# A change to a kernel

A Trainium2 kernel in raw Bass. Each change is traced through the code before it is run; then its result is given, and at the end why.

## The inputs

From the reference program:

~~~python
D_MODEL = 1024
BATCH = 1
SEQ = 1024
DEPTH = 2
N_EVEN = (DEPTH + 1) // 2
N_ODD = DEPTH // 2
LRU_WIDTH = 512
LRU_BLOCKS = 8
LRU_BLOCK = LRU_WIDTH // LRU_BLOCKS
LRU_CONV = 4
LRU_C = 8.0
MLA_HEADS = 8
Q_LORA = 256
KV_LORA = 128
QK_NOPE = 64
QK_ROPE = 32
V_HEAD = 64
ROPE_THETA = 10000.0
Q_BLOCK = 128
EVEN_IN = 2 * LRU_WIDTH + Q_LORA + KV_LORA + QK_ROPE
EVEN_MIX = LRU_WIDTH + MLA_HEADS * V_HEAD
M_HEADS = 4
M_QK = 128
M_V = 256
M_CHUNK = 64
GATE_CAP = 15.0
ODD_IN = 2 * M_HEADS * M_QK + 2 * M_HEADS * M_V + 2 * M_HEADS
ODD_MIX = M_HEADS * M_V
D_FF = 2816
FFN_CONV = 3
EPS = 1e-6
kernel_name = "hybrid_rglru_mla_mlstm_convffn"
~~~

The reference program's inputs, by name, type and shape:

~~~text
x: float32 [1, 1024, 1024]
positions: int32 [1, 1024]
e_norm_g: float32 [1, 1024]
e_w_in: float32 [1, 1024, 1440]
e_lru_conv_w: float32 [1, 4, 512]
e_lru_conv_b: float32 [1, 512]
e_lru_w_a: float32 [1, 8, 64, 64]
e_lru_b_a: float32 [1, 8, 64]
e_lru_w_x: float32 [1, 8, 64, 64]
e_lru_b_x: float32 [1, 8, 64]
e_lru_lambda: float32 [1, 512]
e_q_norm_g: float32 [1, 256]
e_w_qb: float32 [1, 256, 768]
e_kv_norm_g: float32 [1, 128]
e_w_kvb: float32 [1, 128, 1024]
e_w_out: float32 [1, 1024, 1024]
o_norm_g: float32 [1, 1024]
o_w_in: float32 [1, 1024, 3080]
o_b_igate: float32 [1, 4]
o_b_fgate: float32 [1, 4]
o_out_norm_g: float32 [1, 1024]
o_w_out: float32 [1, 1024, 1024]
f_norm_g: float32 [2, 1024]
f_w_up: float32 [2, 1024, 5632]
f_conv_w: float32 [2, 3, 5632]
f_conv_b: float32 [2, 5632]
f_w_down: float32 [2, 2816, 1024]
final_norm_g: float32 [1024]
~~~

## The kernel

This version passes the check below. Parts that the changes do not touch are left out, as marked.

~~~python
from contextlib import ExitStack
import numpy as np
import concourse.bass as bass
from concourse import mybir
ALU = mybir.AluOpType
ACT = mybir.ActivationFunctionType
F32 = mybir.dt.float32
F32R = mybir.dt.float32r
I32 = mybir.dt.int32
AX_X = mybir.AxisListType.X
P = 128
D = 1024
S = 1024
HALF = 512
KT = D // P
TT = S // P
EPS = 1e-6
LRU_W = 512
LRU_T = LRU_W // P
# ... lines 20 to 22 left out
NOPE, ROPE, VH = 64, 32, 64
QK = NOPE + ROPE
# ... lines 25 to 27 left out
GATE_CAP = 15.0
D_FF = 2816
FT = D_FF // P
FG = FT // 2
RING = 4
STAGE = 2
# ... lines 34 to 40 left out
TILES = T_FFN1 + 3 * FT
_cols = {}
# ... lines 43 to 46 left out
    _cols[_name] = _n
    _n += _w
NPAR = _n
C_ID, C_ONE, C_TRI, C_MASKQ, C_MASKS, C_ROPE = 0, P, 2 * P, 3 * P, 4 * P, 5 * P
NCON = 5 * P + 8
# ... lines 52 to 60 left out
        self.eng, self.sem, self.n, self.shift = eng, sem, 0, 0
    def link(self, ins):
        ins.then_inc(self.sem, 1)
        self.n += 1
        self.eng.wait_ge(self.sem, self.shift + self.n)
# ... lines 66 to 71 left out
    def enter(self, i, per):
        self.shift, self.start, self.per = i * per, self.n, per
    def leave(self, count):
        assert self.n - self.start == self.per, (self.n - self.start, self.per)
        self.n += self.per * (count - 1)
        self.shift = 0
def build(nc, wt, xt, pos, par, con, wqb, wkvb, wlru, wg, spill, out):
    with ExitStack() as ctx:
# ... lines 80 to 82 left out
        def sem(name):
            if name not in sems:
                sems[name] = ctx.enter_context(nc.semaphore(name))
            return sems[name]
# ... lines 87 to 89 left out
        KB = 1024
        def at(name, off, shape, dt=F32):
            size = int(np.prod(shape[1:])) * 4
            assert off + size <= room, (name, off, size, room)
            return nc.alloc_sbuf_tensor_at(name, shape, dt, offset=base + off)
        stage = at("stage", 0, [P, STAGE, 1024])
        whi = at("whi", 8 * KB, [P, RING, 1024], F32R)
        wlo = at("wlo", 24 * KB, [P, RING, 1024], F32R)
        ahi = at("ahi", 40 * KB, [P, KT, S], F32R)
        alo = at("alo", 72 * KB, [P, KT, S], F32R)
        c0 = 104 * KB
        cons = at("cons", c0, [P, NCON])
        c0 += NCON * 4
        pars = at("pars", c0, [P, NPAR])
        c0 += -(-NPAR * 4 // 32) * 32
        small = at("small", c0, [P, 96])
# ... lines 106 to 108 left out
        sq = at("sq", nw, [P, 2, S])
        xnf = at("xnf", nw + 8 * KB, [P, 2, S])
        acc = at("acc", nw + 16 * KB, [P, S])
        diag = at("diag", nw + 16 * KB, [P, S])
        sqb = at("sqb", sh, [P, 2, S])
        diagb = at("diagb", sh + 8 * KB, [P, S])
        hT = at("hT", sh, [P, KT, S])
        lr = at("lr", nw, [P, S])
        li = at("li", nw + 4 * KB, [P, S])
        lg = at("lg", nw + 8 * KB, [P, S])
        ls = at("ls", nw + 12 * KB, [P, S])
        lc = at("lc", nw + 16 * KB, [P, S])
        ylru = at("ylru", sh + 16 * KB, [P, LRU_T, S])
        xrp = at("xrp", sh + 32 * KB, [P, S + 3])
        xc = at("xc", sh + 36 * KB + 32, [P, S])
# ... lines 124 to 129 left out
        rt1 = at("rt1", sh + 32 * KB, [P, S])
        rt2 = at("rt2", sh + 36 * KB + 32, [P, S])
        x0 = sh + 41 * KB
        lat = at("lat", x0, [P, 3, S])
        posi = at("posi", x0, [P, S], I32)
        kpe = at("kpe", x0 + 12 * KB, [P, S])
        tab = at("tab", x0 + 16 * KB, [P, S])
        wqb_s = at("wqb_s", x0 + 20 * KB, [P, 2, 1024])
        wlru_s = at("wlru_s", x0 + 20 * KB, [P, LRU_T, 2 * P])
# ... lines 139 to 144 stand in the diff
        upv = at("upv", sh + 52 * KB + 32, [P, S + 2])
        cvg = at("cvg", sh + 56 * KB + 64, [P, S])
        cvv = at("cvv", sh + 60 * KB + 64, [P, S])
        vaug = at("vaug", sh, [P, TT, MH, MVA])
# ... lines 149 to 151 left out
        sigo = at("sigo", q1, [P, 2, HALF])
# ... lines 153 to 185 left out
        lcoef, lexp = small[:, 20:24], small[:, 80:84]
# ... lines 187 to 197 left out
        def pcol(name, i, n=1):
            return pars[:, _cols[name] + i:_cols[name] + i + n]
        ps = psum("ps", [P, 8, HALF])
        halves = [slice(s * HALF, (s + 1) * HALF) for s in range(2)]
        w_landed = [sem(f"w_landed{n}") for n in range(STAGE)]
        w_hi, w_ready, w_used = sem("w_hi"), sem("w_ready"), sem("w_used")
        x_in = [sem(f"x_in{k}") for k in range(KT)]
        x_second = [sem(f"x_second{k}") for k in range(KT)]
        half_done = sem("half_done")
# ... lines 207 to 226 stand in the diff
            for s in range(2):
                for k in range(KT):
                    sp.wait_ge(sem("fin_ready"), s * KT + k + 1)
                    sp.dma_start(out[k * P:(k + 1) * P, halves[s]], hT[:, k, halves[s]]
                                 ).then_inc(sem("out_done"), 16)
            sp.wait_ge(sem("out_done"), 16 * 2 * KT)
        @block.gpsimd
        def _(pool):
            def split(r, landed, hi_count, used):
                slot, st = r % RING, r % STAGE
                pool.wait_ge(w_landed[st], landed)
                if used is not None:
# ... lines 239 to 268 stand in the diff
        norms = ["n0", "nk", "nq", "F0n", "n1", "F1n", "nf"]
        small_norms = {"nk": 1, "nq": 2}
        norm_banks = {"n0": (6, 7), "nk": (0, 1), "nq": (4, 5), "F0n": (6, 7), "n1": (1, 4), "F1n": (6, 7),
                      "nf": (1, 4)}
        tile_by_tile = ("nk", "nq", "F0n", "F1n")
        def units(name):
            tiles = small_norms.get(name, KT)
            if name in tile_by_tile:
                return [(k, s) for k in range(tiles) for s in range(2)]
            return [(k, s) for s in range(2) for k in range(tiles)]
        def nbase(name, kind):
            before = norms[:norms.index(name)]
            wide = [n for n in before if n not in small_norms]
            return {"sq": sum(len(units(n)) for n in before), "acc": 2 * (KT - 2) * len(wide),
                    "half": 2 * len(before), "piece": 2 * KT * len(wide)}[kind]
# ... lines 284 to 287 left out
        def pe_sums(pe, name, s, squares):
            bank = norm_banks[name][s]
            def add(src, first, last):
                for c in range(4):
                    mm = nc.tensor.matmul(ps[:, bank, c:c + 1], src[:, (4 * s + c) * P:(4 * s + c + 1) * P], one_col,
                                          start=first and c == 0, stop=last, skip_group_check=True)
                return mm
            if name in small_norms:
                for k in range(small_norms[name]):
                    pe.wait_ge(sem("norm_sq"), sq_count(name, k, s))
                    mm = add(squares[:, k, :], k == 0, k == small_norms[name] - 1)
            else:
                pe.wait_ge(sem("norm_acc"), acc_count(name, KT - 2, s))
                add(acc, True, False)
                pe.wait_ge(sem("norm_sq"), sq_count(name, KT - 1, s))
                mm = add(squares[:, (KT - 1) % 2, :], False, True)
            mm.then_inc(sem("norm_mean"), 1)
        def pe_spread(pe, name, s, dg):
            pe.wait_ge(sem("norm_diag"), nbase(name, "half") + s + 1)
            nc.tensor.matmul(ps[:, norm_banks[name][s], :], ones, dg[:, halves[s]],
                             start=True, stop=True).then_inc(sem("norm_bc"), 1)
        def act_square(act, name, k, s, src, squares):
            scale = float(small_norms.get(name, KT)) ** -0.5 * float(P) ** -0.5
            if k >= 2:
                act.wait_ge(sem("norm_acc"), acc_count(name, max(1, k - 2), s))
            nc.scalar.activation(squares[:, k % 2, halves[s]], src[:, halves[s]], ACT.Square,
                                 scale=scale).then_inc(sem("norm_sq"), 1)
        def act_std(act, name, s):
            act.wait_ge(sem("norm_mean"), nbase(name, "half") + s + 1)
            nc.scalar.activation(std[:, 4 * s:4 * s + 4], ps[:, norm_banks[name][s], 0:4], ACT.Sqrt,
                                 bias=eps).then_inc(sem("norm_std"), 1)
        def act_squares(act, name, ready, std_at=None):
            for n, (k, s) in enumerate(units(name)):
                ready(k, s)
                act_square(act, name, k, s, hT[:, k, :], sq)
                if n == std_at:
                    act_std(act, name, 0)
        def act_round(act, name, std_0=False):
            if std_0:
                act_std(act, name, 0)
            for n in range(2 * KT):
                if n == 1:
                    act_std(act, name, 1)
                act.wait_ge(sem("norm_xn"), nbase(name, "piece") + n + 1)
                nc.scalar.copy(ahi[:, n % KT, halves[n // KT]], xnf[:, n % 2, 0:HALF]
                               ).then_inc(sem("norm_hi"), 1)
        def dve_accumulate(dve, name, k, s):
            dve.wait_ge(sem("norm_sq"), sq_count(name, k, s))
            if k >= 2:
                dve.wait_ge(sem("norm_acc"), acc_count(name, k - 1, s))
            nc.vector.tensor_tensor(acc[:, halves[s]], (sq[:, 0, :] if k == 1 else acc)[:, halves[s]],
                                    sq[:, k % 2, halves[s]], ALU.add).then_inc(sem("norm_acc"), 1)
        def dve_diagonal(dve, ch, name, s, dg):
            dve.wait_ge(sem("norm_std"), nbase(name, "half") + s + 1)
            ch.link(nc.vector.reciprocal(rstd[:, 4 * s:4 * s + 4], std[:, 4 * s:4 * s + 4]))
            nc.vector.tensor_tensor(dg[:, halves[s]].rearrange("p (c t) -> p c t", c=4),
                                    ident.unsqueeze(1).to_broadcast([P, 4, P]),
                                    rstd[:, 4 * s:4 * s + 4].unsqueeze(2).to_broadcast([P, 4, P]),
                                    ALU.mult).then_inc(sem("norm_diag"), 1)
# ... lines 347 to 350 left out
                dve.wait_ge(sem("norm_hi"), nbase(name, "piece") + n + 1)
                nc.vector.tensor_tensor(alo[:, k, tok], xnf[:, n % 2, 0:HALF], ahi[:, k, tok].bitcast(F32),
                                        ALU.subtract).then_inc(sem("norm_ready"), 1)
            for n, (k, tok) in enumerate(work):
                if n % KT == 0:
                    dve.wait_ge(sem("norm_bc"), nbase(name, "half") + n // KT + 1)
                if n >= 2:
                    lo(n - 2)
                    dve.wait_ge(sem("norm_ready"), nbase(name, "piece") + n - 1)
                nc.vector.scalar_tensor_tensor(out=xnf[:, n % 2, 0:HALF], in0=hT[:, k, tok], scalar=pcol(gain, k),
                                               in1=ps[:, norm_banks[name][n // KT], :], op0=ALU.mult,
                                               op1=ALU.mult).then_inc(sem("norm_xn"), 1)
# ... lines 363 to 366 left out
        def spread_banks(bank):
            return ps[:, bank:bank + 2, :].rearrange("p a b -> p (a b)")
        def product3(bank, wcols, slot, rhs_k, k_first, k_last, tok):
            hi, lo = whi[:, slot, wcols], wlo[:, slot, wcols]
            nc.tensor.matmul(bank, hi, rhs_k[0][:, tok], start=k_first, stop=False)
            nc.tensor.matmul(bank, hi, rhs_k[1][:, tok], start=False, stop=False)
            return nc.tensor.matmul(bank, lo, rhs_k[0][:, tok], start=False, stop=k_last)
        def m_tile(pe, t, slot, banks, evac=None, xn=None):
            pe.wait_ge(w_ready, t + 1)
            for s in range(2):
                if evac is not None:
                    evac(s)
                for k in range(KT):
                    if xn is not None:
                        xn(k, s)
                    mm = product3(ps[:, banks[s], :], slice(k * P, (k + 1) * P), slot,
                                  (ahi[:, k, :], alo[:, k, :]), k == 0, k == KT - 1,
                                  halves[s])
                mm.then_inc(half_done if s == 0 else w_used, 1)
# ... lines 386 to 391 left out
                    pe.wait_ge(sem("norm_ready"), nbase(name, "piece") + s * KT + k + 1)
# ... lines 393 to 490 left out
                def w(i):
                    return pars[:, bass.ds(n * 8 + (col + gv * 4 + i), 1)]
# ... lines 493 to 577 left out
        def dve_out(dve, ch, L, t0, x_count, next_norm):
            hb = half_base(t0)
            for m in range(KT):
                dve.wait_ge(x_in[m], x_count)
                for s in range(2):
                    if s == 0:
                        dve.wait_ge(half_done, hb + m + 1)
                    else:
                        dve.wait_ge(w_used, t0 + m + 1)
                    h = hT[:, m, s * HALF:(s + 1) * HALF]
                    nc.vector.tensor_tensor(h, h, ps[:, 2 * (m % 2) + s, :], ALU.add).then_inc(sem(L + "res"), 1)
                    if m >= 2:
                        dve_accumulate(dve, next_norm, m - 1, s)
# ... lines 591 to 643 stand in the diff
                if part == 0:
                    pe.wait_ge(sem("wh_in"), h * 3 + 3)
                if bank == 0 and not (isinstance(h, int) and h == 0):
                    pe.wait_ge(sem("proj_read"), h * 4 + part)
                s = part % 2
                tok = halves[s]
                if part < 2:
                    for k in range(2):
                        mm = nc.tensor.matmul(ps[:, bank, :], wh[:, par, k * P:(k + 1) * P], lat[:, k, tok],
                                              start=(k == 0), stop=(k == 1))
                else:
                    mm = nc.tensor.matmul(ps[0:NOPE, bank, :], wh[:, par, 2 * P:2 * P + NOPE], lat[:, 2, tok],
                                          start=True, stop=True)
                mm.then_inc(sem("proj"), 1)
            def scores(h, par, k, step):
# ... lines 659 to 662 left out
                    pe.wait_ge(sem("probs"), step)
                b = 1 + 2 * (k % 2)
                n = (qt + 1) * P
                for a in range(0, n, HALF):
                    w = min(HALF, n - a)
                    mm = nc.tensor.matmul(ps[:, b + a // HALF, 0:w], qh[0:QK, par, qt * P:(qt + 1) * P],
                                          kh[0:QK, par, a:a + w], start=True, stop=True)
                mm.then_inc(sem("scores"), 1)
            def transpose(k, step, grp):
                pe.wait_ge(sem("probs"), step + 2)
                for n, (a, w) in enumerate(groups_of(order[k])):
                    pe.wait_ge(sem("pt_read"), grp + n + 1)
                    for kb in range(a, a + w):
                        mm = nc.tensor.transpose(ps[:, 5 + (group_parity[k] + n) % 2, (kb - a) * P:(kb - a + 1) * P],
# ... lines 677 to 679 left out
                pe.wait_ge(sem("o_read"), step + 1)
# ... lines 681 to 692 left out
                pe.wait_ge(sem("o_read"), (p * 16 + (8 + done + 1)) + 1)
# ... lines 694 to 696 left out
                    pe.wait_ge(sem("y_read"), p * 3 + n + 1)
                for b in range(blocks):
                    mm = nc.tensor.transpose(ps[:, 0, b * P:(b + 1) * P], opair[:, first + b, :], ident)
                mm.then_inc(sem("yt"), 1)
# ... lines 701 to 710 left out
                        pe.wait_ge(sem("y_read"), p * 3 + 1)
# ... lines 712 to 728 left out
            pe.wait_ge(sem("y_read"), len(turns) * (HEADS // 2) + 1)
# ... lines 730 to 845 left out
            def chunk_turn(c, blocks):
                for b in blocks:
# ... lines 848 to 851 left out
                    for i in range(4):
                        h, e = 2 * b + i // 2, i % 2
                        mm = nc.tensor.transpose(ps[:, 7, i * P:(i + 1) * P], mhn[:, h, e * P:(e + 1) * P], ident)
# ... lines 855 to 868 left out
            for s in range(2):
                pe_sums(pe, "F1n", s, sq)
            pe_spread(pe, "F1n", 0, diag)
            pe_mlp(pe, "F1", T_FFN1, "nf")
            pe_spread(pe, "nf", 1, diag)
# ... lines 874 to 941 stand in the diff
                    act_square(act, "nq", k, s, lat[:, k, :], sqb)
            for s in range(2):
# ... lines 944 to 950 stand in the diff
                nc.scalar.copy(vtok[:, c, :], ps[:, 2 + c % 2, :]).then_inc(sem("v_read"), 1)
            act.wait_ge(sem("wb_in"), 32)
            def head_weights(h, par):
                if not isinstance(h, int) or h >= 2:
                    act.wait_ge(sem("proj"), h * 4 - 4)
                for n in range(2):
                    nc.scalar.copy(wh[:, par, n * P:(n + 1) * P],
                                   wqb_s[:, n, bass.ds(h * P, P)]).then_inc(sem("wh_in"), 1)
                nc.scalar.copy(wh[:, par, 2 * P:3 * P], wkvb_s[:, bass.ds(h * P, P)]).then_inc(sem("wh_in"), 1)
            def nope(h, par, part, bank=0):
                s = part % 2
                tok = halves[s]
                act.wait_ge(sem("proj"), h * 4 + (part + 1))
                if part < 2:
                    nc.scalar.mul(qh[0:NOPE, par, tok], ps[0:NOPE, bank, :], QK_SCALE).then_inc(sem("q_nope"), 1)
                else:
                    nc.scalar.copy(kh[0:NOPE, par, tok], ps[0:NOPE, bank, :]).then_inc(sem("proj_read"), 1)
# ... lines 968 to 973 left out
                                     accum_out=rsum[:, k % 4:k % 4 + 1]).then_inc(sem("probs"), 1)
# ... lines 975 to 980 left out
            def y_hi(p, n):
                _, first, blocks = turns[n]
                act.wait_ge(sem("yt"), (p * 3 + (n + 1)) + 1)
# ... lines 984 to 986 left out
            def head_pair(p, last=False):
                for i in range(16):
# ... lines 989 to 992 left out
                    for n, (slot, _, _) in enumerate(turns):
                        if par == 1 and k == min(slot + 1, 7):
                            y_hi(p, n)
                    if k < 4 and not (last and par == 1):
                        nope(p * 2 + par + 1, 1 - par, k)
# ... lines 998 to 1004 stand in the diff
                nope(0, 0, part, first_banks[part])
            exps(0, 0)
            with act.Fori(0, HEADS // 2 - 1) as p:
                head_pair(p)
            head_pair(HEADS // 2 - 1, last=True)
            act.wait_ge(sem("o"), 8 * HEADS + 2)
            for k in range(KT):
                act.dma_start(hT[:, k, :], xt[k * P:(k + 1) * P, :]).then_inc(x_in[k], 16)
            act_squares(act, "F0n", lambda k, s: act.wait_ge(sem("L0res"), 2 * k + s + 5))
            act_round(act, "F0n", std_0=True)
            act_mlp(act, ch, "F0", T_FFN0)
            last_added = 2 * KT * (FG - 1) + 4
            act_squares(act, "n1", lambda k, s: act.wait_ge(sem("F0added"), last_added + KT * s + k + 1), KT + 5)
            act.dma_start(spill, hT[:, :, :].rearrange("p a b -> p (a b)")).then_inc(sem("spilled"), 16)
# ... lines 1019 to 1021 left out
            nc.scalar.copy(wghi[:], wgs[:]).then_inc(sem("wg_hi"), 1)
# ... lines 1023 to 1094 left out
            for m in range(KT):
                for s in range(2):
# ... lines 1097 to 1099 left out
                    else:
                        act.wait_ge(w_used, T_L1_O + m + 1)
                    if n >= 2:
                        act.wait_ge(sem("y_gated"), n - 1)
                    nc.scalar.activation(sigo[:, s, :], ps[:, 2 * (m % 2) + s, :],
                                         ACT.Sigmoid).then_inc(sem("sigo"), 1)
            act.wait_ge(w_used, T_L1_OUT)
            for m in range(KT):
                act.wait_ge(sem("y_gated"), 2 * m + 2)
                nc.scalar.copy(ahi[:, m, :].rearrange("p (c t) -> p c t", c=TT),
                               vaug[:, :, m // 2, (m % 2) * P:(m % 2 + 1) * P]).then_inc(sem("L1hi"), 1)
            act.wait_ge(sem("L1mix"), KT)
            for k in range(KT):
                act.dma_start(hT[:, k, :], spill[:, k * S:(k + 1) * S]).then_inc(x_in[k], 16)
            act_squares(act, "F1n", lambda k, s: act.wait_ge(sem("L1res"), 2 * k + s + 5))
            act_round(act, "F1n", std_0=True)
            act_mlp(act, ch, "F1", T_FFN1)
            act_squares(act, "nf", lambda k, s: act.wait_ge(sem("F1added"), last_added + KT * s + k + 1), KT + 5)
            act_std(act, "nf", 1)
# ... lines 1119 to 1132 stand in the diff
            ch.link(nc.vector.tensor_tensor(l1, l1, l2, ALU.mult))
            ch.link(nc.vector.tensor_tensor(l2, l1, l1, ALU.mult))
            ch.link(nc.vector.tensor_scalar(l3, l2, 1.0 / 17, 1.0 / 15, ALU.mult, ALU.add))
            for n in (13, 11, 9, 7, 5, 3, 1):
                ch.link(nc.vector.tensor_tensor(l3, l3, l2, ALU.mult))
                ch.link(nc.vector.tensor_scalar(l3, l3, 1.0 / n, None, ALU.add))
            ch.link(nc.vector.tensor_tensor(l3, l3, l1, ALU.mult))
            ch.link(nc.vector.tensor_scalar(l0, lam, -1.0, 0.0, ALU.mult, ALU.max))
            ch.link(nc.vector.tensor_scalar(l3, l3, 8.0, None, ALU.mult))
# ... lines 1142 to 1181 stand in the diff
            dve.wait_ge(sem("norm_bc"), nbase("nk", "half") + 2)
# ... lines 1183 to 1197 stand in the diff
                                               in1=spread_banks(4), op0=ALU.mult, op1=ALU.mult
                                               ).then_inc(sem("q_normed"), 1)
            for j in range(LRU_T):
                dve.wait_ge(sem("lru_hi"), j + 1)
                nc.vector.tensor_tensor(alo[:, j, :], ylru[:, j, :], ahi[:, j, :].bitcast(F32),
                                        ALU.subtract).then_inc(sem("lru_split"), 1)
            dve.wait_ge(sem("kpe_ready"), 1)
            dve.wait_ge(sem("lru_split"), LRU_T)
            for par in range(2):
                nc.vector.tensor_copy(kh[a32, par, :], kpe[a32, :]).then_inc(sem("kpe_in"), 1)
            def rotate(h, par, part, bank=0):
                tok = slice(part * HALF, (part + 1) * HALF)
                dve.wait_ge(sem("q_nope"), h * 2 + (part + 1))
# ... lines 1211 to 1222 left out
                    dve.wait_ge(sem("probs"), step)
# ... lines 1224 to 1227 left out
                dve.wait_ge(sem("probs"), step + 2)
# ... lines 1229 to 1231 left out
                    dve.wait_ge(sem("yt"), p * 3 + 1)
                nc.vector.tensor_scalar(opair[:, order[k], par * VH:(par + 1) * VH],
                                        ps[:, 7, 0:VH],
                                        rinv[:, k % 2:k % 2 + 1], None, ALU.mult).then_inc(sem("o_read"), 1)
# ... lines 1236 to 1242 left out
                                        ).then_inc(sem("y_read"), 1)
# ... lines 1244 to 1395 left out
                dve.wait_ge(sem("norm_bc"), nbase("nf", "half") + s + 1)
# ... lines 1397 to 1427 left out
    half = ROPE // 2
# ... lines 1429 to 1462 left out
    par = np.zeros((P, NPAR), np.float32)
# ... lines 1464 to 1473 left out
    lru = [a["e_lru_conv_w"][0, n] for n in range(4)] + [a["e_lru_conv_b"][0], a["e_lru_b_a"][0].reshape(-1),
                                                        a["e_lru_b_x"][0].reshape(-1), a["e_lru_lambda"][0]]
# ... lines 1476 to 1481 left out
    con = np.zeros((P, NCON), np.float32)
# ... lines 1483 to 1495 left out
    pos = np.ascontiguousarray(np.broadcast_to(a["positions"][0][None, :], (P, S)))
# ... lines 1497 to 1506 left out
~~~

## The check

Each version is built for the chip and then run in the instruction-level simulator with its race detector on. The run must end, and the outputs must be finite and agree with the reference within bounds. A version can fail by a data race, a semaphore race, a deadlock, NaN or inf, wrong values, a read of memory that it has not written, or a refusal by the build. The simulator fills memory that was never written with NaN and refuses most reads of bytes that still belong to an earlier tile. The race detector takes semaphore waits and drains, with what follows from them, as order. Queue order serves between TensorE's matmuls and transposes, except in the row-tile case below; on another engine it does not order a compute instruction's write after an earlier compute instruction's read, whatever the distance. It also counts as data races, when nothing orders them, two engines on one PSUM bank and 32-partition quadrant, reads included; two matmuls from different row tiles of one tiling mode into one bank and quadrant; and two Pool instructions in which different Q7 cores both read or both write the same 16 partitions, the cores being counted from each operand's start partition. A wait on an engine's compute instruction covers its earlier compute instructions. Most reads of SBUF or PSUM bytes last written under another tensor's name are refused, padding included.

## Change 1, to the kernel above

~~~diff
--- before.py
+++ after.py
@@ -139,6 +139,7 @@
         wlfix = at("wlfix", x0 + 24 * KB, [P, 2, 2 * P])
         wkvb_s = at("wkvb_s", x0 + 28 * KB, [P, 1024])
         wh = at("wh", x0 + 32 * KB, [P, 2, 3 * P])
+        rbc = at("rbc", x0 + 32 * KB, [P, S])
         hid_hi = at("hid_hi", sh + 32 * KB, [P, 2, S], F32R)
         hid_lo = at("hid_lo", sh + 40 * KB, [P, 2, S], F32R)
         upg = at("upg", sh + 48 * KB, [P, S + 2])
@@ -207,20 +208,19 @@
         block = ctx.enter_context(nc.Block())
         @block.sync
         def _(sp):
-            sp.dma_start(cons[:], con).then_inc(sem("const_in"), 16)
-            sp.dma_start(pars[:], par).then_inc(sem("const_in"), 16)
+            sp.dma_start(pars[:], par).then_inc(sem("pars_in"), 16)
             def load(t, n, round_):
                 if n is not None:
                     sp.wait_ge(w_ready, n)
                 sp.dma_start(stage[:, round_, :], wt[bass.ds(t * P, P), :]).then_inc(w_landed[round_], 16)
+            load(0, None, 0)
             for s in range(2):
                 for k in range(KT):
                     sp.dma_start(hT[:, k, halves[s]], xt[k * P:(k + 1) * P, halves[s]]
                                  ).then_inc((x_in, x_second)[s][k], 16)
-                if s == 0:
-                    for t in range(STAGE):
-                        load(t, None, t)
-                    sp.dma_start(posi[64:128, :], pos[64:128, :]).then_inc(sem("pos_in"), 16)
+                    if s == 0 and k == 3:
+                        load(1, None, 1)
+            sp.dma_start(posi[64:128, :], pos[64:128, :]).then_inc(sem("pos_in"), 16)
             with sp.Fori(1, TILES // STAGE) as i:
                 for r in range(STAGE):
                     load(i * STAGE + r, (i - 1) * STAGE + r + 1, r)
@@ -239,30 +239,38 @@
                     pool.wait_ge(w_used, used)
                 nc.gpsimd.tensor_tensor(whi[:, slot, :], stage[:, st, :], one_col.to_broadcast([P, 1024]),
                                         ALU.mult).then_inc(w_hi, 1)
+                rest(r, hi_count)
+            def rest(r, hi_count):
+                slot, st = r % RING, r % STAGE
                 pool.wait_ge(w_hi, hi_count)
                 nc.gpsimd.tensor_tensor(wlo[:, slot, :], stage[:, st, :], whi[:, slot, :].bitcast(F32),
                                         ALU.subtract).then_inc(w_ready, 1)
-            pool.wait_ge(sem("const_in"), 32)
             for r in range(RING):
-                split(r, 16 * (r // STAGE + 1), r + 1, None)
+                rest(r, r + 1)
             ch = Chain(pool, sem("pool_chain"))
             rows = slice(64, 128)
             pool.wait_ge(w_ready, RING)
+            pool.wait_ge(sem("const_in"), 16)
             pool.wait_ge(sem("pos_in"), 16)
             posf, ang, turns_part = lat[rows, 2, :], lat[rows, 1, :], lat[rows, 0, :]
             def rc(n):
                 return cons[rows, C_ROPE + n:C_ROPE + n + 1]
+            def subtract_turns(part):
+                ch.link(nc.gpsimd.tensor_scalar(turns_part, posf, -part, None, ALU.mult))
+                ch.link(nc.gpsimd.tensor_tensor(ang, ang, turns_part, ALU.add))
             ch.link(nc.gpsimd.tensor_copy(posf, posi[rows, :]))
             ch.link(nc.gpsimd.tensor_scalar(ang, posf, rc(0), None, ALU.mult))
             ch.link(nc.gpsimd.tensor_scalar(posf, ang, 1.0 / TWO_PI, rc(1), ALU.mult, ALU.add))
             ch.link(nc.gpsimd.tensor_scalar(posf, posf, MAGIC, MAGIC, ALU.add, ALU.subtract))
+            for r in range(RING):
+                split(r, (RING // STAGE + r // STAGE + 1) * 16, RING + r + 1, r + 1)
+            pool.wait_ge(w_ready, 2 * RING)
             for part in (RED1, RED2, RED3):
-                ch.link(nc.gpsimd.tensor_scalar(turns_part, posf, -part, None, ALU.mult))
-                ch.link(nc.gpsimd.tensor_tensor(ang, ang, turns_part, ALU.add))
+                subtract_turns(part)
             ch.link(nc.gpsimd.tensor_scalar(ang, ang, rc(2), SIN_MAX, ALU.add, ALU.min))
             nc.gpsimd.tensor_scalar(ang, ang, -SIN_MAX, None, ALU.max).then_inc(sem("angles"), 1)
             pool.wait_ge(sem("angles"), 1)
-            with pool.Fori(1, TILES // RING) as i:
+            with pool.Fori(2, TILES // RING) as i:
                 for r in range(RING):
                     split(r, (i * (RING // STAGE) + r // STAGE + 1) * 16, i * RING + r + 1,
                           (i - 1) * RING + r + 1)
@@ -591,53 +599,67 @@
             dve_diagonal(dve, ch, next_norm, 0, diag)
         @block.tensor
         def _(pe):
-            for name in ("lru_pre", "yt"):
-                pe.sem_inc(sem(name), 1)
+            pe.sem_inc(sem("yt"), 1)
             pe.sem_inc(sem("o"), 2)
-            pe.wait_ge(sem("const_in"), 32)
-            pe_sums(pe, "n0", 0, sq)
-            pe_spread(pe, "n0", 0, diag)
-            pe_sums(pe, "n0", 1, sq)
-            pe_spread(pe, "n0", 1, diag)
-            with pe.Fori(0, LRU_T // 2) as i:
-                for jj in range(2):
-                    j = i * 2 + jj
-                    t = i * 4 + 2 * jj
-                    m_tile(pe, t, 2 * jj, (0, 1), lambda s: pe.wait_ge(sem("xr_read"), j * 2 + 1),
-                           lambda k, s: pe.wait_ge(sem("norm_ready"), s * KT + k + 1))
-                    m_tile(pe, t + 1, 2 * jj + 1, (2, 3), lambda s: pe.wait_ge(sem("gelu"), j + 1))
-                    pe.wait_ge(sem("xc_ready"), j + 2)
-                    pe.wait_ge(sem("wlfix_in"), j + 1)
-                    pe.wait_ge(sem("lru_r"), j + 1)
-                    pe.wait_ge(sem("lru_i"), j + 1)
-                    for g in range(2):
-                        for s in range(2):
-                            nc.tensor.matmul(ps[:, 4 + 2 * g + s, :], wlfix[:, jj, g * P:(g + 1) * P],
-                                             xc[:, s * HALF:(s + 1) * HALF], start=True, stop=True
-                                             ).then_inc(sem("lru_pre"), 1)
+            def raw_tiles():
+                pe.wait_ge(w_ready, 2)
+                for s in range(2):
+                    for k in range(KT):
+                        if s == 1 and k == 2:
+                            pe_sums(pe, "n0", 0, sq)
+                        if s == 1 and k == 6:
+                            pe_spread(pe, "n0", 0, diag)
+                        pe.wait_ge(sem("norm_ready"), s * KT + k + 1)
+                        for n in range(2):
+                            mm = product3(ps[:, 2 * n + s, :], slice(k * P, (k + 1) * P), n,
+                                          (ahi[:, k, :], alo[:, k, :]), k == 0, k == KT - 1, halves[s])
+                            if k == KT - 1:
+                                mm.then_inc(half_done if s == 0 else w_used, 1)
+                pe_sums(pe, "n0", 1, sq)
+                pe_spread(pe, "n0", 1, diag)
+            def lru_gates(j):
+                pe.wait_ge(sem("xc_ready"), j + 1)
+                pe.wait_ge(sem("wlfix_in"), j + 1)
+                if j == 0:
+                    pe.wait_ge(sem("rbc_in"), 2)
+                else:
+                    pe.wait_ge(sem("lru_r"), j)
+                    pe.wait_ge(sem("lru_i"), j)
+                for g in range(2):
+                    for s in range(2):
+                        nc.tensor.matmul(ps[:, 4 + 2 * g + s, :], wlfix[:, j % 2, g * P:(g + 1) * P],
+                                         xc[:, s * HALF:(s + 1) * HALF], start=True, stop=True
+                                         ).then_inc(sem("lru_pre"), 1)
+            pe.wait_ge(sem("const_in"), 16)
+            raw_tiles()
+            for j in range(1, LRU_T):
+                m_tile(pe, 2 * j, 2 * j % RING, (0, 1), lambda s: pe.wait_ge(sem("xr_out"), 2 * j + s - 1))
+                lru_gates(j - 1)
+                m_tile(pe, 2 * j + 1, (2 * j + 1) % RING, (2, 3), lambda s: pe.wait_ge(sem("gt_out"), j))
             t = 2 * LRU_T
-            pe.wait_ge(sem("xr_read"), 2 * LRU_T + 1)
-            m_tile(pe, t, t % RING, (0, 1))
-            pe.wait_ge(sem("gelu"), LRU_T + 1)
-            m_tile(pe, t + 1, (t + 1) % RING, (2, 3))
+            m_tile(pe, t, t % RING, (0, 1), lambda s: pe.wait_ge(sem("xr_out"), 2 * LRU_T + s - 1))
+            lru_gates(LRU_T - 1)
+            m_tile(pe, t + 1, (t + 1) % RING, (2, 3), lambda s: pe.wait_ge(sem("gt_out"), LRU_T))
             for s in range(2):
                 pe_sums(pe, "nk", s, sqb)
             for s in range(2):
                 pe_spread(pe, "nk", s, diagb)
-            pe.wait_ge(sem("lru_r"), LRU_T + 1)
+            pe.wait_ge(sem("lru_r"), LRU_T)
             m_tile(pe, t + 2, (t + 2) % RING, (4, 5))
-            pe.wait_ge(sem("lru_i"), LRU_T + 1)
+            pe.wait_ge(sem("lru_i"), LRU_T)
             m_tile(pe, t + 3, (t + 3) % RING, (6, 7))
+            pe.wait_ge(sem("lat_in"), 3)
             for s in range(2):
                 pe_sums(pe, "nq", s, sqb)
-            for s in range(2):
-                pe_spread(pe, "nq", s, diagb)
             pe.wait_ge(sem("wb_in"), 32)
             pe.wait_ge(sem("kv_normed"), 1)
             wv = wkvb_s[:, :].rearrange("p (h e) -> p h e", h=HEADS)[:, :, NOPE:NOPE + VH]
             for c in range(TT):
                 if c >= 2:
                     pe.wait_ge(sem("v_read"), c - 1)
+                if c == 4:
+                    for s in range(2):
+                        pe_spread(pe, "nq", s, diagb)
                 nc.tensor.matmul(ps[:, 2 + c % 2, :], lat[:, 2, c * P:(c + 1) * P], wv,
                                  start=True, stop=True).then_inc(sem("v_mm"), 1)
             def project(h, par, part, bank=0):
@@ -874,68 +896,77 @@
         @block.scalar
         def _(act):
             ch = Chain(act, sem("act_chain"))
-            for name in ("xr_read", "gelu", "lru_r", "lru_i", "probs"):
-                act.sem_inc(sem(name), 1)
+            act.sem_inc(sem("probs"), 1)
             act.sem_inc(sem("pt_read"), 2)
+            act.dma_start(cons[:], con).then_inc(sem("const_in"), 16)
             act.dma_start(wlru_s[:], wlru).then_inc(sem("wlru_in"), 16)
             act.dma_start(wkvb_s[:], wkvb).then_inc(sem("wb_in"), 16)
-            act.wait_ge(sem("const_in"), 32)
-            act.wait_ge(sem("eps_set"), 1)
+            act.wait_ge(sem("pars_in"), 16)
             act.wait_ge(sem("lam_abs"), 1)
             nc.scalar.activation(l1, l0, ACT.Exp).then_inc(sem("lam_exp"), 1)
-            act_squares(act, "n0", lambda k, s: act.wait_ge((x_in, x_second)[s][k], 16), KT + 1)
-            act_round(act, "n0")
+            def first_hi(r):
+                act.wait_ge(w_landed[r % STAGE], 16 * (r // STAGE + 1))
+                nc.scalar.copy(whi[:, r, :], stage[:, r % STAGE, :]).then_inc(w_hi, 1)
+            def raw_hi(k, s):
+                act.wait_ge((x_in, x_second)[s][k], 16)
+                nc.scalar.mul(ahi[:, k, halves[s]], hT[:, k, halves[s]], pcol("e_g", k)).then_inc(sem("norm_hi"), 1)
+            def spread_read(s):
+                act.wait_ge(sem("norm_bc"), nbase("n0", "half") + s + 1)
+                nc.scalar.copy(rbc[:, halves[s]], ps[:, norm_banks["n0"][s], :]).then_inc(sem("rbc_in"), 1)
+            act.wait_ge(sem("eps_set"), 1)
+            first_hi(0)
+            for n, (k, s) in enumerate(units("n0")):
+                raw_hi(k, s)
+                act_square(act, "n0", k, s, hT[:, k, :], sq)
+                if n == 2:
+                    first_hi(1)
+                if n in (8, 10):
+                    first_hi(n // 2 - 2)
+                if n == KT + 5:
+                    act_std(act, "n0", 0)
+            spread_read(0)
+            act_std(act, "n0", 1)
+            spread_read(1)
             def lru_par(j, n):
-                return pars[:, bass.ds(j * 8 + (_cols["lru"] + n), 1)]
+                return pcol("lru", j * 8 + n)
+            def gate_weights(j):
+                if j >= 2:
+                    act.wait_ge(sem("lru_pre"), 4 * (j - 1))
+                nc.scalar.copy(wlfix[:, j % 2, :], wlru_s[:, j, :]).then_inc(sem("wlfix_in"), 1)
             act.wait_ge(sem("wlru_in"), 16)
             act.wait_ge(sem("lcoef"), 1)
-            with act.Fori(0, LRU_T // 2) as i:
-                for jj in range(2):
-                    j = i * 2 + jj
-                    t = i * 4 + 2 * jj
-                    act.wait_ge(sem("lru_pre"), j * 4 + 1)
-                    nc.scalar.copy(wlfix[:, jj, :], wlru_s[:, bass.ds(j, 1), :].rearrange("p a b -> p (a b)")
-                                   ).then_inc(sem("wlfix_in"), 1)
-                    act.wait_ge(sem("xc_ready"), j + 1)
-                    act.wait_ge(half_done, t + 1)
-                    nc.scalar.copy(xrp[:, 3:3 + HALF], ps[:, 0, :]).then_inc(sem("xr_read"), 1)
-                    act.wait_ge(w_used, t + 1)
-                    nc.scalar.copy(xrp[:, 3 + HALF:3 + S], ps[:, 1, :]).then_inc(sem("xr_read"), 1)
-                    act.wait_ge(sem("ylru"), j + 1)
-                    act.wait_ge(w_used, t + 2)
-                    nc.scalar.activation(lg[:, :], spread_banks(2), ACT.Gelu_apprx_tanh).then_inc(sem("gelu"), 1)
-                    act.wait_ge(sem("lru_pre"), j * 4 + 2 + 1)
-                    nc.scalar.activation(lr[:, :], spread_banks(4), ACT.Sigmoid,
-                                         bias=lru_par(j, 5)).then_inc(sem("lru_r"), 1)
-                    act.wait_ge(sem("lru_pre"), j * 4 + 4 + 1)
-                    nc.scalar.activation(li[:, :], spread_banks(6), ACT.Sigmoid,
-                                         bias=lru_par(j, 6)).then_inc(sem("lru_i"), 1)
-                    act.wait_ge(sem("lru_r"), j + 2)
-                    nc.scalar.activation(lc[:, :], lr[:, :], ACT.Exp,
-                                         scale=small[:, bass.ds(j + 80, 1)]).then_inc(sem("lru_a"), 1)
-                    act.wait_ge(sem("lru_a"), j + 1)
-                    nc.scalar.activation(lr[:, :], lr[:, :], ACT.Tanh,
-                                         scale=small[:, bass.ds(j + 20, 1)]).then_inc(sem("lru_u"), 1)
-                    act.wait_ge(sem("lru_u"), j + 1)
-                    nc.scalar.activation(ls[:, :], lr[:, :], ACT.Sqrt).then_inc(sem("lru_sq"), 1)
+            for j in range(2):
+                gate_weights(j)
+            for j in range(LRU_T):
+                act.wait_ge(sem("gt_out"), j + 1)
+                nc.scalar.activation(lg[:, :], lg[:, :], ACT.Gelu_apprx_tanh).then_inc(sem("gelu"), 1)
+                act.wait_ge(sem("lru_pre"), 4 * j + 2)
+                nc.scalar.activation(lr[:, :], spread_banks(4), ACT.Sigmoid,
+                                     bias=lru_par(j, 5)).then_inc(sem("lru_r"), 1)
+                act.wait_ge(sem("lru_pre"), 4 * j + 4)
+                if j >= 1:
+                    act.wait_ge(sem("ylru"), j)
+                nc.scalar.activation(li[:, :], spread_banks(6), ACT.Sigmoid,
+                                     bias=lru_par(j, 6)).then_inc(sem("lru_i"), 1)
+                act.wait_ge(sem("lru_r"), j + 1)
+                nc.scalar.activation(lc[:, :], lr[:, :], ACT.Exp, scale=lexp[:, j:j + 1]).then_inc(sem("lru_a"), 1)
+                act.wait_ge(sem("lru_a"), j + 1)
+                nc.scalar.activation(lr[:, :], lr[:, :], ACT.Tanh, scale=lcoef[:, j:j + 1]).then_inc(sem("lru_u"), 1)
+                act.wait_ge(sem("lru_u"), j + 1)
+                nc.scalar.activation(ls[:, :], lr[:, :], ACT.Sqrt).then_inc(sem("lru_sq"), 1)
+                if j + 2 < LRU_T:
+                    gate_weights(j + 2)
+                if j == 1:
+                    act.wait_ge(sem("angles"), 1)
+                    nc.scalar.activation(tab[64:128, :], lat[64:128, 1, :], ACT.Sin,
+                                         scale=cons[64:128, C_ROPE + 3:C_ROPE + 4]).then_inc(sem("tab_ready"), 1)
             t = 2 * LRU_T
-            act.wait_ge(sem("lru_pre"), 4 * LRU_T + 1)
             act.dma_start(wqb_s[:], wqb).then_inc(sem("wb_in"), 16)
-            act.wait_ge(sem("angles"), 1)
-            nc.scalar.activation(tab[64:128, :], lat[64:128, 1, :], ACT.Sin,
-                                 scale=cons[64:128, C_ROPE + 3:C_ROPE + 4]).then_inc(sem("tab_ready"), 1)
-            act.wait_ge(sem("tab_ready"), 1)
-            def latent(n, t, banks):
-                act.wait_ge(w_used, t + 1)
-                nc.scalar.copy(lat[:, n, :], spread_banks(banks)).then_inc(sem("lat_in"), 1)
-            latent(2, t, 0)
             act.wait_ge(sem("lat_in"), 1)
             for s in range(2):
                 act_square(act, "nk", 0, s, lat[:, 2, :], sqb)
-            latent(0, t + 1, 2)
             for s in range(2):
                 act_std(act, "nk", s)
-            latent(1, t + 2, 4)
             for k in range(2):
                 act.wait_ge(sem("lat_in"), k + 2)
                 for s in range(2):
@@ -944,7 +975,7 @@
                 act_std(act, "nq", s)
             act.wait_ge(w_used, T_L0_OUT)
             for j in range(LRU_T):
-                act.wait_ge(sem("ylru"), j + 2)
+                act.wait_ge(sem("ylru"), j + 1)
                 nc.scalar.copy(ahi[:, j, :], ylru[:, j, :]).then_inc(sem("lru_hi"), 1)
             for c in range(TT):
                 act.wait_ge(sem("v_mm"), c + 1)
@@ -998,7 +1029,7 @@
                     if k == 4 and not last:
                         head_weights(p * 2 + par + 2, par)
             act.wait_ge(sem("kpe_in"), 2)
-            act.wait_ge(sem("ylru"), LRU_T + 1)
+            act.wait_ge(sem("ylru"), LRU_T)
             head_weights(0, 0)
             head_weights(1, 1)
             for part in range(4):
@@ -1119,14 +1150,30 @@
         @block.vector
         def _(dve):
             ch = Chain(dve, sem("dve_chain"))
-            for name in ("ylru", "xc_ready", "y_read", "o_read"):
+            for name in ("y_read", "o_read"):
                 dve.sem_inc(sem(name), 1)
+            dve.sem_inc(sem("norm_xn"), 2 * KT)
             nc.vector.memset(eps, EPS).then_inc(sem("eps_set"), 1)
             dve.sem_inc(sem("L0res"), 4)
-            dve.wait_ge(sem("const_in"), 32)
+            nc.vector.memset(xrp[:, 0:3], 0.0).then_inc(sem("xr_head"), 1)
+            dve.wait_ge(sem("pars_in"), 16)
             lam = pars[:, _cols["lru"]:_cols["lru"] + 8 * LRU_T].rearrange("p (j n) -> p j n", n=8)[:, :, 7]
             nc.vector.scalar_tensor_tensor(out=l0, in0=lam, scalar=-1.0, in1=lam, op0=ALU.mult,
                                            op1=ALU.min).then_inc(sem("lam_abs"), 1)
+            def raw_lo(k, s):
+                dve.wait_ge(sem("norm_hi"), s * KT + k + 1)
+                nc.vector.scalar_tensor_tensor(out=alo[:, k, halves[s]], in0=hT[:, k, halves[s]],
+                                               scalar=pcol("e_g", k), in1=ahi[:, k, halves[s]].bitcast(F32),
+                                               op0=ALU.mult, op1=ALU.subtract).then_inc(sem("norm_ready"), 1)
+            for s in range(2):
+                for k in range(KT):
+                    raw_lo(k, s)
+                    if 2 <= k:
+                        dve_accumulate(dve, "n0", k - 1, s)
+                    if s == 1 and k == 5:
+                        dve.wait_ge(sem("const_in"), 16)
+                        dve_diagonal(dve, ch, "n0", 0, diag)
+            dve_diagonal(dve, ch, "n0", 1, diag)
             dve.wait_ge(sem("lam_exp"), 1)
             ch.link(nc.vector.tensor_scalar(l2, l1, 2.0, None, ALU.add))
             ch.link(nc.vector.reciprocal(l2, l2))
@@ -1142,40 +1189,70 @@
             ch.link(nc.vector.scalar_tensor_tensor(out=lcoef, in0=l0, scalar=4.0, in1=l3, op0=ALU.mult,
                                                    op1=ALU.add))
             nc.vector.tensor_scalar(lexp, lcoef, -2.0, None, ALU.mult).then_inc(sem("lcoef"), 1)
-            for k in range(1, KT - 1):
-                dve_accumulate(dve, "n0", k, 0)
-            for k in range(1, KT - 1):
-                dve_accumulate(dve, "n0", k, 1)
-                if k == 2:
-                    dve_diagonal(dve, ch, "n0", 0, diag)
-            dve_norm(dve, ch, "n0", "e_g")
-            ch.link(nc.vector.memset(xrp[:, 0:3], 0.0))
-            with dve.Fori(0, LRU_T // 2) as i:
-                ch.enter(i, 2 * 7)
-                for jj in range(2):
-                    j = i * 2 + jj
-                    def w(n):
-                        return pars[:, bass.ds(j * 8 + (_cols["lru"] + n), 1)]
-                    dve.wait_ge(sem("xr_read"), j * 2 + 2 + 1)
-                    dve.wait_ge(sem("lru_pre"), j * 4 + 1)
-                    ch.link(nc.vector.tensor_scalar(xc[:, :], xrp[:, 0:S], w(0), w(4), ALU.mult, ALU.add))
-                    for n in (1, 2):
-                        ch.link(nc.vector.scalar_tensor_tensor(out=xc[:, :], in0=xrp[:, n:n + S], scalar=w(n),
-                                                               in1=xc[:, :], op0=ALU.mult, op1=ALU.add))
-                    nc.vector.scalar_tensor_tensor(out=xc[:, :], in0=xrp[:, 3:3 + S], scalar=w(3), in1=xc[:, :],
-                                                   op0=ALU.mult, op1=ALU.add).then_inc(sem("xc_ready"), 1)
-                    dve.wait_ge(sem("lru_i"), j + 2)
-                    dve.wait_ge(sem("xc_ready"), j + 2)
-                    ch.link(nc.vector.tensor_tensor(li[:, :], li[:, :], xc[:, :], ALU.mult))
-                    dve.wait_ge(sem("lru_sq"), j + 1)
-                    ch.link(nc.vector.scalar_tensor_tensor(out=ls[:, :], in0=lc[:, :], scalar=1.0, in1=ls[:, :],
-                                                           op0=ALU.add, op1=ALU.mult))
-                    ch.link(nc.vector.tensor_tensor(ls[:, :], ls[:, :], li[:, :], ALU.mult))
-                    y = ylru[:, bass.ds(j, 1), :].rearrange("p a b -> p (a b)")
-                    ch.link(nc.vector.tensor_tensor_scan(y, lc[:, :], ls[:, :], 0.0, ALU.mult, ALU.add))
-                    dve.wait_ge(sem("gelu"), j + 2)
-                    nc.vector.tensor_tensor(y, y, lg[:, :], ALU.mult).then_inc(sem("ylru"), 1)
-            ch.leave(LRU_T // 2)
+            def lru_col(j, n):
+                return pcol("lru", j * 8 + n)
+            def branch_in(j):
+                if j >= 1:
+                    dve.wait_ge(sem("xc_ready"), j)
+                for s in range(2):
+                    if s == 0:
+                        dve.wait_ge(half_done, 2 * j + 1)
+                    else:
+                        dve.wait_ge(w_used, 2 * j + 1)
+                    dve.wait_ge(sem("rbc_in"), s + 1)
+                    nc.vector.tensor_tensor(xrp[:, 3 + s * HALF:3 + (s + 1) * HALF], ps[:, s, :], rbc[:, halves[s]],
+                                            ALU.mult).then_inc(sem("xr_out"), 1)
+            def branch_conv(j):
+                dve.wait_ge(sem("xr_out"), 2 * j + 2)
+                if j == 0:
+                    dve.wait_ge(sem("xr_head"), 1)
+                else:
+                    dve.wait_ge(sem("lru_pre"), 4 * j)
+                ch.link(nc.vector.tensor_scalar(xc[:, :], xrp[:, 0:S], lru_col(j, 0), lru_col(j, 4),
+                                                ALU.mult, ALU.add))
+                for n in (1, 2):
+                    ch.link(nc.vector.scalar_tensor_tensor(out=xc[:, :], in0=xrp[:, n:n + S], scalar=lru_col(j, n),
+                                                           in1=xc[:, :], op0=ALU.mult, op1=ALU.add))
+                nc.vector.scalar_tensor_tensor(out=xc[:, :], in0=xrp[:, 3:3 + S], scalar=lru_col(j, 3), in1=xc[:, :],
+                                               op0=ALU.mult, op1=ALU.add).then_inc(sem("xc_ready"), 1)
+            def branch_input(j):
+                dve.wait_ge(sem("lru_i"), j + 1)
+                dve.wait_ge(sem("xc_ready"), j + 1)
+                ch.link(nc.vector.tensor_tensor(li[:, :], li[:, :], xc[:, :], ALU.mult))
+            def branch_scan(j):
+                dve.wait_ge(sem("lru_sq"), j + 1)
+                ch.link(nc.vector.scalar_tensor_tensor(out=ls[:, :], in0=lc[:, :], scalar=1.0, in1=ls[:, :],
+                                                       op0=ALU.add, op1=ALU.mult))
+                ch.link(nc.vector.tensor_tensor(ls[:, :], ls[:, :], li[:, :], ALU.mult))
+                ch.link(nc.vector.tensor_tensor_scan(ylru[:, j, :], lc[:, :], ls[:, :], 0.0, ALU.mult, ALU.add))
+                dve.wait_ge(sem("gelu"), j + 1)
+                nc.vector.tensor_tensor(ylru[:, j, :], ylru[:, j, :], lg[:, :], ALU.mult).then_inc(sem("ylru"), 1)
+            def gate_in(j):
+                if j >= 1:
+                    dve.wait_ge(sem("ylru"), j)
+                dve.wait_ge(w_used, 2 * j + 2)
+                nc.vector.tensor_tensor(lg[:, :], spread_banks(2), rbc[:, :], ALU.mult).then_inc(sem("gt_out"), 1)
+            for j in range(LRU_T):
+                branch_in(j)
+                if j >= 1:
+                    branch_input(j - 1)
+                branch_conv(j)
+                if j >= 1:
+                    branch_scan(j - 1)
+                gate_in(j)
+            def latent(n, t, bank):
+                dve.wait_ge(w_used, t + 1)
+                nc.vector.tensor_tensor(lat[:, n, :], spread_banks(bank), rbc[:, :], ALU.mult
+                                        ).then_inc(sem("lat_in"), 1)
+            t = 2 * LRU_T
+            dve.wait_ge(sem("tab_ready"), 1)
+            latent(2, t, 0)
+            branch_input(LRU_T - 1)
+            branch_scan(LRU_T - 1)
+            latent(0, t + 1, 2)
+            dve.wait_ge(sem("ylru"), LRU_T)
+            tabr = lg[64:128, :]
+            ch.link(nc.vector.tensor_tensor(tabr, tab[64:128, :], rbc[64:128, :], ALU.mult))
             dve.wait_ge(sem("lat_in"), 1)
             for s in range(2):
                 dve_diagonal(dve, ch, "nk", s, diagb)
@@ -1183,15 +1260,15 @@
             nc.vector.scalar_tensor_tensor(out=lat[:, 2, :], in0=lat[:, 2, :], scalar=pcol("kv_g", 0),
                                            in1=spread_banks(0), op0=ALU.mult, op1=ALU.mult
                                            ).then_inc(sem("kv_normed"), 1)
+            latent(1, t + 2, 4)
+            for s in range(2):
+                dve_diagonal(dve, ch, "nq", s, diagb)
             dve.wait_ge(w_used, T_L0_OUT)
-            dve.wait_ge(sem("tab_ready"), 1)
             a32, b32 = slice(NOPE, QK), slice(QK, P)
             kr = spread_banks(6)
-            nc.vector.tensor_tensor(rt1[a32, :], kr[a32, :], tab[a32, :], ALU.mult)
-            ch.link(nc.vector.tensor_tensor(rt2[a32, :], kr[b32, :], tab[b32, :], ALU.mult))
+            nc.vector.tensor_tensor(rt1[a32, :], kr[a32, :], lg[a32, :], ALU.mult)
+            ch.link(nc.vector.tensor_tensor(rt2[a32, :], kr[b32, :], lg[b32, :], ALU.mult))
             nc.vector.tensor_tensor(kpe[a32, :], rt1[a32, :], rt2[a32, :], ALU.add).then_inc(sem("kpe_ready"), 1)
-            for s in range(2):
-                dve_diagonal(dve, ch, "nq", s, diagb)
             dve.wait_ge(sem("norm_bc"), nbase("nq", "half") + 2)
             for k in range(2):
                 nc.vector.scalar_tensor_tensor(out=lat[:, k, :], in0=lat[:, k, :], scalar=pcol("q_g", k),
~~~

### Trace

1. The hunks, in order.
   - `rbc` is placed at x0+32 KiB, on top of `wh`.
   - SP splits `const_in` into `const_in`/`pars_in`, and loads weight tile 0, then x, with tile 1 after k=3.
   - Pool runs only `rest` for tiles 0-3, splits tiles 4-7 inside the angle work, and starts its loop at 2.
   - PE multiplies raw x for tiles 0 and 1 interleaved (banks 0-3), runs n0 in banks 6/7, unrolls the LRU tiles, adds `lat_in` 3 and moves the nq spread to c == 4.
   - ACT makes `whi` for tiles 0-3 and raw `ahi`, copies `rbc`, and has a new gate loop.
   - DVE makes raw `alo`, scales PSUM by `rbc`, has a new branch order, and takes latents and `tabr`. The sem offsets for `ylru`, `lru_*`, `xr_read` and `gelu` go.

2. Constants. Each of `const_in` and `pars_in` has one DMA of 16. Pool waits `const_in` before `rc(0)` and before `one_col` in `split`; `rest` needs neither. DVE waits it before `ident`, PE at its start. In the printed lines ACT reads `cons` only for Sin, after `angles`, which follows Pool's wait. Closed.

3. Weight pipeline. ACT `first_hi(r)` waits `w_landed[r%2]` at 16, 16, 32, 32. Pool `rest(r)` waits `w_hi` r+1, then gives `w_ready` r+1. SP's `load(2)` waits `w_ready` 1, so stage 0 is refilled after both readers. Does `first_hi(2)` at n = 8 stall? SP has no other wait before it, and Pool `rest(0)` needs only `w_hi` 1, given before the first unit. The next splits wait landed 48, 48, 64, 64, `w_used` 1-4 and `w_hi` 5-8. Pool's loop at i=2 begins with landed 80, `w_hi` 9, used 5, which continues the run. ACT's four `w_hi` increments are all waited for before Pool's fifth.

4. Pool cores. Could the 64-row operations overlap the 128-row splits? Each angle operation is linked, `pool.wait_ge(w_ready, RING)` precedes them, and `w_ready` 2*RING precedes the reductions. After the last one, `angles` is waited for. The skill's warning about Q7 cores is met.

5. n0 loop across ACT, DVE and PE. For unit (2,0), `raw_hi` precedes the square, which waits accumulate 1; DVE gives that after `raw_lo(2,0)`, needing `norm_hi` 3, already issued. For (4,0), accumulate 2 follows `raw_lo(3,0)`. At s=1, k=2 PE sums half 0, whose accumulates 1-6 finished with `raw_lo(7,0)`. ACT's `act_std(0)` comes after (5,1); it needs `norm_mean` 1, which PE gives after `norm_ready` 10. DVE's diagonal at (5,1) needs that std; PE's spread at k=6 needs that diagonal. No cycle. `diag` lies on `acc`, but half 0 of `acc` was read before `norm_mean` 1, and half 1 is disjoint.

6. Counts. Raw work gives 16 each of `norm_hi` and `norm_ready`, and 2 each of `norm_diag`, `norm_std` and `norm_bc`. `norm_xn` gets 16 through `dve.sem_inc(sem("norm_xn"), 2 * KT)`, so F0n's first piece waits 17. Tiles 0 and 1 give `half_done` 1, 2 and `w_used` 1, 2, tile 0 first. TensorE matmuls complete in program order, so `w_used` 1 means slot 0 is free.

7. PSUM. `product3` writes bank 2n+s. `branch_in(0)` reads bank 0 after `half_done` 1, while PE writes bank 2 or later ones. Tile 2 waits `xr_out` 1 then 2; tile 8 waits 7 then 8. Odd tiles wait `gt_out` j. Banks 4-7 for gate 0 wait `rbc_in` 2, after both spread reads; later gates wait `lru_r` j and `lru_i` j. Tiles 10 and 11 wait for 4 of each. For nq, banks 4/5 are written after `lat_in` 3, the reading of `latent(1)`; that wait also covers banks 2/3 for v.

8. LRU buffers, ACT against DVE. j=0: gelu waits `gt_out` 1. j=1: `branch_input(0)` waits `lru_i` 1, `branch_conv(1)` waits `lru_pre` 4, `branch_scan(0)` waits `lru_sq` 1 and `gelu` 1, then `gate_in(1)` waits `ylru` 1. ACT's next turn starts at `gt_out` 2, so writes of `lr`, `lc`, `ls` and `lg` follow the earlier scan and square root. j=3 is the same with `ylru` 3. `xrp` is rewritten after `xc_ready` j. `lr`, `li` and `lc` cover `sq` and `acc`/`diag`, whose PE reads precede `lru_pre`. Closed.

9. Is the removed `lru_pre` wait before `act.dma_start(wqb_s[:], wqb)` a loss? `wqb_s` spans x0+20 to 28 KiB, over `wlru_s` and `wlfix`. ACT's turn j=3 waits `lru_pre` 16, meaning every gate matmul read `wlfix`, and PE had waited `wlfix_in` 4. `wlfix` slot j%2 waits 4(j-1). The order remains.

10. Deadlock through `angles`. ACT waits it at j=1; Pool needs `w_used` 4, that is tile 3, which needs `gt_out` 1 and gate 0. None of these needs `angles`. DVE's `tab_ready` comes after all four `gate_in`; ACT at j=2 and 3 needs only those and PE. Closed.

11. Latents and the angle bytes. `latent(2)` waits `tab_ready`, which follows Pool's use of `lat[rows]` and ACT's Sin. `lat_in` 1, 2, 3 are tiles 8, 9, 10, as ACT's `k + 2` assumes. `tabr` writes `lg` after `ylru` 4 and is linked; the k-rotation reads `lg` under that name. Whether left-out attention tensors use those bytes is not printed. The visible attention writes through ACT's head weights wait `kpe_in`.

12. The moved nq spread reads `diagb` at c == 4, after v matmuls 0-3. ACT may already copy v tiles 0-3. Where `vtok` lies is left out; PE summed `sqb` before any v, and copy 4 waits `v_mm` 5, after the spreads. A 16 KiB `vtok` at `sh` would therefore remain ordered. DVE writes nq's `diagb` after nk's `norm_bc` 2.

13. `rbc` lifetime and space. Its last reads are `latent(1)` and `tabr`. `wh` is first written after `kpe_in` 2, later on DVE. The 1 KiB beyond `wh` belongs to lines not printed, and `room` is also left out, so the total cannot be formed.

14. Arithmetic. The norm factor depends only on the token, the free axis of every product. It is applied to the LRU branch, the gate, three latents and, through `tabr`, the k-rope. Gain `e_g` stays inside `ahi`/`alo`. `nc.scalar.mul` with a [P,1] operand is an activation scale, which ScalarE takes.

15. Weighing. No printed line shows a fault. The riskiest access is the `wqb_s` DMA over `wlfix`, closed by `act.wait_ge(sem("lru_pre"), 4 * j + 4)` at j=3. What remains open is layout in unprinted lines: `vtok`, the bytes of `lg` during v, and the 1 KiB behind `wh`. The forecast is a pass.

Verdict before the run: it passes the check (chance of passing: 79 in 100).

### Result

The version passed the check. It also gave the right result on a Trainium2 chip.

## Why change 1 passed

A near version failed with a data race:

~~~text
RaceCondition: Serialization hazard (Pool instruction with Q7 core 4 reading SBUF partitions 64-79 then Pool instruction with Q7 core 0 reading SBUF partitions 64-79): the earlier instruction is Pool instruction #9 and engine Pool is only synchronized with Pool instructions through #7 when the current instruction issues; two Q7 cores both reading, or both writing, the same 16 SBUF partitions at the same time can corrupt data and hang the Pool engine (seen on trn2 hardware). Make the Pool engine wait for the earlier instruction's completion before it issues the current one.
Earlier instruction:
[cut]
~~~

From that version to this one:

~~~diff
--- before.py
+++ after.py
@@ -250,4 +250,5 @@
             ch = Chain(pool, sem("pool_chain"))
             rows = slice(64, 128)
+            pool.wait_ge(w_ready, RING)
             pool.wait_ge(sem("const_in"), 16)
             pool.wait_ge(sem("pos_in"), 16)
@@ -264,8 +265,10 @@
             for r in range(RING):
                 split(r, (RING // STAGE + r // STAGE + 1) * 16, RING + r + 1, r + 1)
+            pool.wait_ge(w_ready, 2 * RING)
             for part in (RED1, RED2, RED3):
                 subtract_turns(part)
             ch.link(nc.gpsimd.tensor_scalar(ang, ang, rc(2), SIN_MAX, ALU.add, ALU.min))
             nc.gpsimd.tensor_scalar(ang, ang, -SIN_MAX, None, ALU.max).then_inc(sem("angles"), 1)
+            pool.wait_ge(sem("angles"), 1)
             with pool.Fori(2, TILES // RING) as i:
                 for r in range(RING):
@@ -646,4 +649,5 @@
             pe.wait_ge(sem("lru_i"), LRU_T)
             m_tile(pe, t + 3, (t + 3) % RING, (6, 7))
+            pe.wait_ge(sem("lat_in"), 3)
             for s in range(2):
                 pe_sums(pe, "nq", s, sqb)
@@ -1189,4 +1193,6 @@
                 return pcol("lru", j * 8 + n)
             def branch_in(j):
+                if j >= 1:
+                    dve.wait_ge(sem("xc_ready"), j)
                 for s in range(2):
                     if s == 0:
@@ -1223,4 +1229,6 @@
                 nc.vector.tensor_tensor(ylru[:, j, :], ylru[:, j, :], lg[:, :], ALU.mult).then_inc(sem("ylru"), 1)
             def gate_in(j):
+                if j >= 1:
+                    dve.wait_ge(sem("ylru"), j)
                 dve.wait_ge(w_used, 2 * j + 2)
                 nc.vector.tensor_tensor(lg[:, :], spread_banks(2), rbc[:, :], ALU.mult).then_inc(sem("gt_out"), 1)
~~~

The easiest place to break is Pool's switch from full-height weight work to rows 64-127. `rest(r)` reads `stage` from partition 0, so core 4 reads partitions 64-79. The next compute instruction, `ch.link(nc.gpsimd.tensor_copy(posf, posi[rows, :]))`, starts at partition 64, so core 0 reads the same 16. The deciding rule is in the check and the message: two Q7 cores may not both read the same 16 partitions unless Pool has waited for the earlier instruction.

`pool.wait_ge(w_ready, RING)` supplies that wait, since each `rest` gives one `w_ready`. The near version lacks it. There, ACT's `first_hi(3)` waits `w_landed[1]` 32, which SP reaches only after `w_ready` 2, so Pool's `w_hi` 4 covers `rest(1)` but neither `rest(2)` nor `rest(3)`. That fits "only synchronized with Pool instructions through #7" with #9 reported. The pair is likely `rest(3)` and the `tensor_copy`; the message names neither.

The reductions after the second group of splits switch the same way and are held by `pool.wait_ge(w_ready, 2 * RING)`; that wait's absence alone is not run. In the other direction each linked angle operation is waited for, and `pool.wait_ge(sem("angles"), 1)` covers the last.

The trace in hindsight. The forecast was right. Step 4 decided it: it asked whether the 64-row operations could overlap the 128-row splits and closed that with the lines the near version lacks. It leans on the skill's warning, which concerns stale cross-core reads after writes; the shared-read rule is the check's.

Step 1 is inexact where it has SP split `const_in`: SP now loads only `pars`, and `act.dma_start(cons[:], con)` puts the other load on ACT's queue. The counts in step 2 hold either way.

Step 7 is false in "while PE writes bank 2 or later ones": after `half_done` 1 the rest of tile 1's half 0 goes to bank 2, then half 1 goes to banks 1 and 3 and n0 to 6 and 7. Only bank 0's absence matters.

Steps 11, 12 and 13 rested on left-out layout (`vtok`, `lg`'s bytes, the 1 KiB beyond `wh`). The pass settles these for the simulator, and the chip result was right too.

To carry over. When Pool work starting at partition 64 is placed beside Pool work starting at partition 0, check at each switch, in both directions, that Pool has waited on the completion of every earlier instruction whose Q7 cores share those 16-partition groups.
